# A change to a kernel

A Trainium2 kernel in Tile. Each change is traced through the code before it is run; then its result is given, and at the end why.

## The inputs

From the reference program:

~~~python
D_MODEL = 1024
BATCH = 1
SEQ = 512
DEPTH = 2
N_MIXERS = 4
D_FF = 2816
NORM_EPS = 1e-6
N_SUBLAYERS = 3
N_ADA = 3 * N_SUBLAYERS
POOL_WINDOWS = (2, 4, 8, 16)
POOL_GROUP = D_MODEL // len(POOL_WINDOWS)
POOL_MAX_W = max(POOL_WINDOWS)
FOX_HEADS = 16
FOX_HEAD_DIM = D_MODEL // FOX_HEADS
FOX_BLOCK = 128
S5_GROUP = 16
S5_GROUPS = D_MODEL // S5_GROUP
S5_STATE = 64
S5_DT_MIN = 1e-3
S5_DT_MAX = 1e-1
CONV_WIDTH = 3
LAYERS_PER_MIXER = tuple(len(range(m, DEPTH, N_MIXERS)) for m in range(N_MIXERS))
HEAD_DIM = 64
A_HEADS = 8
B_HEADS = 4
DILATED_CONFIGS = ((128, 1), (512, 4), (2048, 16))
MAX_WINDOW = 2048
Q_BLOCK = 128
A_WIDTH = A_HEADS * HEAD_DIM
B_QK_WIDTH = B_HEADS * 2 * HEAD_DIM
B_V_WIDTH = B_HEADS * 2 * HEAD_DIM
ATTN_IN = 3 * A_WIDTH + 2 * B_QK_WIDTH + B_V_WIDTH
ATTN_OUT = A_WIDTH + B_V_WIDTH
ATTN_SPLITS = (A_WIDTH, 2 * A_WIDTH, 3 * A_WIDTH, 3 * A_WIDTH + B_QK_WIDTH, 3 * A_WIDTH + 2 * B_QK_WIDTH)
LRU_WIDTH = D_MODEL
LRU_BLOCKS = 8
def setup_inputs(seed=0):
    out = dict(first_inputs(seed))
    for name, value in second_inputs(seed + 1).items():
        if name != "x":
            out[name + "_2"] = value
    return out
def setup_inputs(seed=0):
    import zlib
    import numpy as np
    out = dict(_drawn_inputs(seed))
    spreads = {}
    factors = {'norm_g': 3.893,
     'pool_scale': 3.228,
     'fox_q_gain': 8.0,
     'fox_k_gain': 8.0,
     'attn_norm_2': 3.626,
     'a_q_norm_2': 32.708,
     'a_k_norm_2': 40.372,
     'b_q_norm_2': 7.292,
     'b_k_norm_2': 7.352,
     'b_sub_norm_2': 157.857,
     'b_lam_q1_2': 32.448,
     'b_lam_k1_2': 200.0,
     'rec_norm_2': 20.439,
     'rec_conv_b_2': 13.783,
     'rec_gate_a_b_2': 58.646,
     'rec_gate_x_b_2': 57.278,
     'ffn_norm_2': 18.45,
     'ffn_conv_b_2': 31.924}
    for name, (base, spread) in spreads.items():
        noise = np.random.default_rng([zlib.crc32(name.encode()), seed]).standard_normal(out[name].shape)
        drawn = base * np.exp(spread * noise) if base else spread * noise
        out[name] = __import__('jax').numpy.asarray(drawn.astype(out[name].dtype))
    for name, factor in factors.items():
        out[name] = (out[name] * factor).astype(out[name].dtype)
    return out
~~~

## The kernel

This version passes the check below. Parts that the changes do not touch are left out, as marked.

~~~python
import math
import numpy as np
import concourse.bass as bass
from concourse import mybir
F32 = mybir.dt.float32
F32R = mybir.dt.float32r
I32 = mybir.dt.int32
AF = mybir.ActivationFunctionType
ALU = mybir.AluOpType
AX = mybir.AxisListType
P = 128
S = 512
NT = S // P
D = 1024
KD = D // P
EPS = 1e-6
NEG = -1e30
DFF = 2816
FDIM = 3072
CH = 8
NCHUNK = 501
FULL = [(0, S)]
HALVES = [(0, 256), (256, 512)]
VECS = [("ada_b", 144), ("norm_g", 48), ("pool_scale", 8), ("attn_norm_2", 8), ("rec_norm_2", 8),
# ... lines 25 to 28 left out
VOFF = {}
# ... lines 30 to 33 left out
NV = _o
def f32(ap):
    return ap.bitcast(F32)
class Net:
    def __init__(self, tc, ins, out, pools):
        self.tc, self.nc, self.i, self.out = tc, tc.nc, ins, out
        self.con, self.wp, self.act, self.sm, self.ps, self.dr = pools
        self.order = []
        self.cur = None
        self.ada_q = []
        self.n = 0
    def name(self, s):
        self.n += 1
        return f"{s}_{self.n}"
    def slot(self, dt=F32, w=512, s="a"):
        return self.act.tile([P, w], dt, tag="act", name=self.name(s))
    def small(self, w, s="s"):
        return self.sm.tile([P, w], F32, tag=f"sm{w}", name=self.name(s))
    def bank(self, tag, s="ps"):
        return self.ps.tile([P, 512], F32, tag=tag, name=self.name(s))
    def vec(self, name, k=0, n=1):
        o = VOFF[name] + k
        return self.vecs[:, o:o + n]
    def weight(self, *desc):
        nc = self.nc
        n = len(self.order)
        c, k = divmod(n, CH)
        if k == 0:
            with self.tc.high_priority(offset=PRE):
                raw = self.wp.tile([P, CH * P], F32, tag="raw", name=self.name("raw"), bufs=RAWB)
                h = self.wp.tile([P, CH * P], F32R, tag="wh", name=self.name("wh"), bufs=WB)
                l = self.wp.tile([P, CH * P], F32R, tag="wl", name=self.name("wl"), bufs=WB)
                nc.sync.dma_start(raw, self.i["wstream"][c])
                nc.scalar.activation(h, raw, AF.Copy)
                nc.vector.tensor_tensor(l, raw, f32(h), ALU.subtract)
            self.cur = (h, l)
            if self.ada_q:
                self.ada_tile(*self.ada_q.pop(0))
        self.order.append(desc)
        return self.cur[0][:, k * P:(k + 1) * P], self.cur[1][:, k * P:(k + 1) * P]
    def weight2(self, descs):
        for d in descs:
            self.weight(*d)
        k = (len(self.order) - 1) % CH - 1
        return self.cur[0][:, k * P:(k + 2) * P], self.cur[1][:, k * P:(k + 2) * P]
    def mm3(self, out, w, x, start, stop):
        mm = self.nc.tensor.matmul
        mm(out, w[0], x[0], start=start, stop=False)
        mm(out, w[0], x[1], start=False, stop=False)
        mm(out, w[1], x[0], start=False, stop=stop)
    def split(self, y, h, l, hbias=None):
        self.nc.scalar.activation(h, y, AF.Copy)
        self.nc.vector.tensor_tensor(l, y, f32(h), ALU.subtract)
    def ada_tile(self, l, s, comp, k):
        nc = self.nc
        col = (l * 9 + s * 3 + comp) * KD + k
        raw = self.wp.tile([P, D], F32, tag="raw", name=self.name("raw"), bufs=RAWB)
        nc.sync.dma_start(raw, self.i["ada_t"][l, ((s * 3 + comp) * KD + k) * P:((s * 3 + comp) * KD + k + 1) * P, :])
        nc.vector.tensor_tensor_reduce(raw, raw, self.cond, 1.0, self.vec("ada_b", col), ALU.mult, ALU.add,
                                       self.mod[:, col:col + 1])
    def ada_need(self, l, s, comps):
        for comp in comps:
            for k in range(KD):
                self.ada_q.append((l, s, comp, k))
    def ada_flush(self):
        while self.ada_q:
            self.ada_tile(*self.ada_q.pop(0))
    def modcols(self, l, s, comp):
        o = (l * 9 + s * 3 + comp) * KD
        return self.mod[:, o:o + KD]
    def adaln_cols(self, l, s):
        a = self.small(KD, "ada_a")
        self.nc.vector.scalar_tensor_tensor(a, self.modcols(l, s, 1), 1.0, self.vec("norm_g", (l * 3 + s) * KD, KD),
                                            ALU.add, ALU.mult)
        return a, self.modcols(l, s, 0)
    def gate_cols(self, l, s, half):
        c = self.small(KD, "coef")
        nc = self.nc
        if half:
            nc.vector.tensor_scalar(c, self.modcols(l, s, 2), 0.5, 0.5, ALU.mult, ALU.add)
        else:
            nc.vector.tensor_scalar(c, self.modcols(l, s, 2), 1.0, None, ALU.add)
        return c
    def rstd(self, ss, w, n):
        nc = self.nc
        v, y, t = self.small(w, "v"), self.small(w, "y"), self.small(w, "t")
        nc.vector.tensor_scalar(v, ss, 1.0 / n, EPS, ALU.mult, ALU.add)
        nc.vector.tensor_scalar(y.bitcast(I32), v.bitcast(I32), -0.5, 1597463007, ALU.mult, ALU.add)
        for _ in range(3):
            nc.vector.tensor_tensor(t, y, y, ALU.mult)
            nc.vector.scalar_tensor_tensor(t, t, -0.5, v, ALU.mult, ALU.mult)
            nc.vector.scalar_tensor_tensor(y, t, 1.5, y, ALU.add, ALU.mult)
        return y
    def square(self, m, t0, t1, late):
        nc = self.nc
        if m == 0:
            if t0 == 0:
                self.acc = self.slot(s="acc")
            nc.scalar.activation(self.acc[:, t0:t1], self.x[:, 0, t0:t1], AF.Square)
            return
        sq = self.slot(s="sq")
        nc.scalar.activation(sq[:, :t1 - t0], self.x[:, m, t0:t1], AF.Square)
        eng = nc.vector if late else nc.gpsimd
        eng.tensor_tensor(self.acc[:, t0:t1], self.acc[:, t0:t1], sq[:, :t1 - t0], ALU.add)
    def norm(self, gain, shift, split=True):
        nc = self.nc
        hs = [self.slot(F32R, s="hn") for _ in range(KD)] if split else None
        ls = [self.slot(F32R, s="ln") for _ in range(KD)] if split else None
        ys = [self.slot(s="yn") for _ in range(KD)]
        for t0, t1 in HALVES:
# ... lines 144 to 153 left out
            for k in range(KD):
# ... lines 155 to 163 left out
                else:
                    nc.scalar.activation(h, y, AF.Identity, bias=shift[:, k:k + 1])
                    nc.vector.scalar_tensor_tensor(l, y, shift[:, k:k + 1], f32(h), ALU.add, ALU.subtract)
        return list(zip(hs, ls)) if split else ys
    def residual(self, m, t0, t1, ps, coef, final, late=False):
        nc = self.nc
        x = self.x[:, m, t0:t1]
        if coef is None:
            nc.vector.tensor_tensor(x, ps[:, t0:t1], x, ALU.add)
        else:
            nc.vector.scalar_tensor_tensor(x, ps[:, t0:t1], coef[:, m:m + 1], x, ALU.mult, ALU.add)
        if final == "norm":
            self.square(m, t0, t1, late)
        elif final == "out":
            nc.sync.dma_start(self.out[m][:, t0:t1], x)
    def project_out(self, xs, desc, coef, final):
        n = len(xs)
        tail = TAIL if final == "norm" else 0
        for m in range(KD - tail):
            ps = self.bank("mm")
            for k in range(n):
                self.mm3(ps, self.weight(*desc(k, m)), xs[k], k == 0, k == n - 1)
            self.residual(m, 0, S, ps, coef, final)
        if tail:
            ws = {m: [self.weight(*desc(k, m)) for k in range(n)] for m in range(KD - tail, KD)}
            pss = {m: self.bank("mm") for m in ws}
            for t0, t1 in HALVES:
                for m in ws:
                    for k in range(n):
                        self.mm3(pss[m][:, t0:t1], ws[m][k], (xs[k][0][:, t0:t1], xs[k][1][:, t0:t1]), k == 0, k == n - 1)
                    self.residual(m, t0, t1, pss[m], coef, final, late=True)
    def project(self, xs, descs, parts):
        pss = [self.bank("mm") for _ in descs]
        n = len(xs)
# ... lines 198 to 212 left out
        hn = self.norm(a, shift)
# ... lines 214 to 230 left out
    def pool(self):
# ... lines 232 to 234 left out
        coef = self.gate_cols(0, 1, False)
        nc.vector.tensor_tensor(coef, coef, self.vec("pool_scale", 0, KD), ALU.mult)
        xs = []
        for k in range(KD):
            w = 2 << (k // 2)
            cur, d = ys[k], 1
            while d < w:
# ... lines 242 to 244 left out
                eng.tensor_tensor(nxt[:, d:], cur[:, d:], cur[:, :S - d], ALU.add)
                cur, d = nxt, 2 * d
            nc.vector.tensor_tensor(cur[:, :w - 1], cur[:, :w - 1], self.rcnt[:, :w - 1], ALU.mult)
            nc.vector.tensor_tensor(cur[:, :w - 1], cur[:, :w - 1], ys[k][:, :w - 1], ALU.subtract)
            nc.vector.scalar_tensor_tensor(cur[:, w - 1:], cur[:, w - 1:], 1.0 / w, ys[k][:, w - 1:], ALU.mult, ALU.subtract)
            h, l = self.slot(F32R), self.slot(F32R)
            self.split(cur, h, l)
            xs.append((h, l))
        for m in range(KD):
            g, e = divmod(m, 2)
            ps = self.bank("mm")
            for k in range(2):
                self.mm3(ps, self.weight("pool_w", (0, g), k, e), xs[2 * g + k], k == 0, k == 1)
            self.residual(m, 0, S, ps, coef, "norm")
    def proj_tok(self, hn, desc):
        pss = [self.bank("mm") for _ in range(2)]
        mm = self.nc.tensor.matmul
        for k in range(KD):
            wh, wl = self.weight2(desc(k))
            for i in range(NT):
                o = pss[i // 2][:, (i % 2) * 256:(i % 2) * 256 + 256]
                xh, xl = hn[k][0][:, i * P:(i + 1) * P], hn[k][1][:, i * P:(i + 1) * P]
                mm(o, xh, wh, start=k == 0 and i % 2 == 0, stop=False)
                mm(o, xh, wl, start=False, stop=False)
                mm(o, xl, wh, start=False, stop=k == KD - 1 and i % 2 == 1)
        return pss
    def proj_v(self, hn, desc):
        vs = []
        for i, ps in enumerate(self.proj_tok(hn, desc)):
            v = self.slot(s="v")
            (self.nc.scalar.copy if i else self.nc.vector.tensor_copy)(v, ps)
            vs.append(v)
        return lambda j, c, w: vs[j // 2][:, (j % 2) * 256 + c:(j % 2) * 256 + c + w]
    def proj_qk(self, hn, desc, gq, gk):
        nc = self.nc
        raws = []
        ss = self.small(16, "ss")
        for b, ps in enumerate(self.proj_tok(hn, desc)):
            raw = self.slot(s="qk")
            nc.scalar.copy(raw, ps)
            sq = self.slot(s="sq")
            nc.gpsimd.tensor_tensor(sq, raw, raw, ALU.mult)
            nc.vector.tensor_reduce(ss[:, b * 8:(b + 1) * 8], sq.rearrange("p (h e)->p h e", e=64), AX.X, ALU.add)
            raws.append(raw)
        r = self.rstd(ss, 16, 64)
        for b, raw in enumerate(raws):
            v = raw.rearrange("p (h e)->p h e", e=64)
            nc.vector.tensor_tensor(v, v, r[:, b * 8:(b + 1) * 8].unsqueeze(2).broadcast_to([P, 8, 64]), ALU.mult)
        out = []
        for b, g in ((0, gq), (1, gk)):
            t = self.bank("t")
            for i in range(NT):
                c = (i % 2) * 256 + b * P
                nc.tensor.transpose(t[:, i * P:(i + 1) * P], raws[i // 2][:, c:c + P], self.ident)
            h, l = self.slot(F32R, s="qkh"), self.slot(F32R, s="qkl")
            nc.scalar.activation(h, t, AF.Identity, scale=g)
            nc.vector.scalar_tensor_tensor(l, t, g, f32(h), ALU.mult, ALU.subtract)
            out.append((h, l))
        return out
    def scores(self, qk, j, bias):
        nc = self.nc
        q, k = qk
        o = 64 * j
        nmax, rs = self.small(4, "nmax"), self.small(4, "rs")
        ps = []
        for i in range(NT):
            n = P * (i + 1)
            s = self.bank("s", "score")
            qh, ql = (t[o:o + 64, i * P:(i + 1) * P] for t in q)
            kh, kl = (t[o:o + 64, :n] for t in k)
            nc.tensor.matmul(s[:, :n], qh, kh, start=True, stop=False)
            nc.tensor.matmul(s[:, :n], qh, kl, start=False, stop=False)
            nc.tensor.matmul(s[:, :n], ql, kh, start=False, stop=True)
            p = self.slot(s="p")
            init = 3e38
            for c, b in bias(i):
                w = b.shape[1]
                nc.vector.tensor_tensor_reduce(p[:, c:c + w], s[:, c:c + w], b, -1.0, init, ALU.add, ALU.min,
                                               nmax[:, i:i + 1])
                init = nmax[:, i:i + 1]
            nc.scalar.activation(p[:, :n], p[:, :n], AF.Exp, bias=nmax[:, i:i + 1], scale=-1.0,
                                 accum_out=rs[:, i:i + 1])
            ps.append(p)
        return ps, rs
    def values(self, ps, v, o):
        nc = self.nc
        pts = []
        for j in range(NT):
            t = self.bank("t", "pt")
            for i in range(j, NT):
                nc.tensor.transpose(t[:, (i - j) * P:(i - j + 1) * P], ps[i][:, j * P:(j + 1) * P], self.ident)
            pt = self.slot(s="pt")
            n = (NT - j) * P
            (nc.scalar.copy if j % 2 else nc.vector.tensor_copy)(pt[:, :n], t[:, :n])
            pts.append(pt)
        for i in range(NT):
            for j in range(i + 1):
                nc.tensor.matmul(o(i), pts[j][:, (i - j) * P:(i - j + 1) * P], v(j), start=j == 0, stop=j == i)
    def out_pair(self, ot):
        nc = self.nc
        t = self.bank("t")
        for i in range(NT):
            nc.tensor.transpose(t[:, i * P:(i + 1) * P], ot[:, i * P:(i + 1) * P], self.ident)
        h, l = self.slot(F32R, s="oh"), self.slot(F32R, s="ol")
        nc.scalar.copy(h, t)
        nc.vector.tensor_tensor(l, t, f32(h), ALU.subtract)
        return h, l
    def plain_pair(self, qk, bias2, v):
        nc = self.nc
        o = self.bank("o")
        ov = o.rearrange("p (i h e)->p i h e", i=NT, h=2)
        rc = self.small(8, "rc")
        rcv = rc.rearrange("p (i h)->p i h", h=2)
        for hh in range(2):
            ps, rs = self.scores(qk, hh, bias2[hh])
            nc.vector.reciprocal(rcv[:, :, hh], rs)
            self.values(ps, lambda t, hh=hh: v(t, hh), lambda i, hh=hh: ov[:, i, hh, :])
        ot = self.slot(s="ot")
        nc.vector.tensor_tensor(ot.rearrange("p (g e)->p g e", e=64), o.rearrange("p (g e)->p g e", e=64),
                                rc.unsqueeze(2).broadcast_to([P, 8, 64]), ALU.mult)
        return ot
    def fox(self):
        nc = self.nc
        a, shift = self.adaln_cols(1, 1)
        hn = self.norm(a, shift)
        gq = self.small(1, "gq")
        nc.vector.tensor_scalar(gq, self.vec("fox_q_gain"), 0.125, None, ALU.mult)
        gk = self.vec("fox_k_gain")
        W = "fox_w_in"
        pf = self.bank("mm")
        for k in range(KD):
            self.mm3(pf, self.weight(W, (0,), k, 24), hn[k], k == 0, k == KD - 1)
        z, e, mn = self.slot(), self.slot(), self.slot()
        nh = 16
        nc.scalar.activation(z[:nh], pf[:nh], AF.Identity, bias=self.vec("fox_b_f")[:nh])
        nc.scalar.activation(e[:nh], z[:nh], AF.Abs)
        nc.scalar.activation(e[:nh], e[:nh], AF.Exp, scale=-1.0)
        nc.scalar.activation(e[:nh], e[:nh], AF.Ln, bias=1.0)
        nc.vector.tensor_scalar(mn[:nh], z[:nh], 0.0, None, ALU.min)
        nc.vector.tensor_tensor(e[:nh], e[:nh], mn[:nh], ALU.subtract)
        cum = self.slot(s="cum")
        nc.vector.tensor_tensor_scan(cum[:nh], self.ones_row[:nh], e[:nh], 0.0, ALU.mult, ALU.add)
        cumd = self.dr.tile([nh, S], F32, tag="cum", name=self.name("cumd"))
        nc.sync.dma_start(cumd, cum[:nh])
        ots = []
        for p in range(8):
            if p % 2 == 0:
                v = self.proj_v(hn, lambda k: [(W, (0,), k, 16 + p), (W, (0,), k, 17 + p)])
            t = self.proj_qk(hn, lambda k: [(W, (0,), k, p), (W, (0,), k, 8 + p)], gq, gk)
            biases = []
            for hh in range(2):
                head = 2 * p + hh
                b = self.slot(s="fb")
                nc.sync.dma_start(b, cumd[head:head + 1, :].broadcast_to([P, S]))
                bt = self.slot(s="fbt")
                nc.gpsimd.tensor_tensor(bt.rearrange("p (i e)->p i e", i=NT), b.rearrange("p (i e)->p i e", i=NT),
                                        self.tri.unsqueeze(1).broadcast_to([P, NT, P]), ALU.add)
                def bias(i, b=b, bt=bt):
                    d = (i * P, bt[:, i * P:(i + 1) * P])
                    return [(0, b[:, :i * P]), d] if i else [d]
                biases.append(bias)
            c0 = (p % 2) * P
            ots.append(self.plain_pair(t, biases, lambda j, hh, v=v, c0=c0: v(j, c0 + hh * 64, 64)))
        outs = [self.out_pair(ot) for ot in ots]
        coef = self.gate_cols(1, 1, False)
        self.project_out(outs, lambda k, m: ("fox_w_o", (0,), k, m), coef, "norm")
    def toeplitz(self, h):
        b = self.slot(s="tb")
        self.nc.sync.dma_start(b, self.i["toep"][h])
        return lambda i: [(0, b[:, S - P * (i + 1):])]
    def hybrid(self):
        nc = self.nc
        hn = self.norm(self.vec("attn_norm_2", 0, KD), None)
        W = "attn_w_in_2"
        gs = {}
        for n in "ab":
            g = self.small(1, "gq")
            nc.vector.tensor_scalar(g, self.vec(f"{n}_q_norm_2"), 0.125, None, ALU.mult)
            gs[n] = (g, self.vec(f"{n}_k_norm_2"))
        lv = self.lamv
        ls = self.small(4, "lam")
        junk = self.slot()
        for t in range(2):
            nc.vector.tensor_tensor_reduce(junk[:, :64], lv[:, 128 * t:128 * t + 64], lv[:, 128 * t + 64:128 * t + 128],
                                           1.0, 0.0, ALU.mult, ALU.add, ls[:, t:t + 1])
        nc.scalar.activation(ls[:, :2], ls[:, :2], AF.Exp)
        nlam = self.small(1, "nlam")
        lam_init = 0.8 - 0.6 * math.exp(-0.3 * 0)
        nc.vector.tensor_tensor(nlam, ls[:, 1:2], ls[:, 0:1], ALU.subtract)
        nc.vector.tensor_scalar(nlam, nlam, -lam_init, None, ALU.add)
        ots = []
        for p in range(4):
            if p % 2 == 0:
                v = self.proj_v(hn, lambda k: [(W, (0,), k, 8 + p), (W, (0,), k, 9 + p)])
            t = self.proj_qk(hn, lambda k: [(W, (0,), k, p), (W, (0,), k, 4 + p)], *gs["a"])
            biases = [self.toeplitz(2 * p + hh) for hh in range(2)]
            c0 = (p % 2) * P
            ots.append(self.plain_pair(t, biases, lambda j, hh, v=v, c0=c0: v(j, c0 + hh * 64, 64)))
        for h in range(4):
            if h % 2 == 0:
                v = self.proj_v(hn, lambda k: [(W, (0,), k, 20 + h), (W, (0,), k, 21 + h)])
            t = self.proj_qk(hn, lambda k: [(W, (0,), k, 12 + h), (W, (0,), k, 16 + h)], *gs["b"])
            bias = self.toeplitz(8 + h)
            p0, r0 = self.scores(t, 0, bias)
            p1, r1 = self.scores(t, 1, bias)
            mix, rc = self.small(4, "mix"), self.small(4, "rc")
            nc.vector.reciprocal(mix, r1)
            nc.vector.scalar_tensor_tensor(mix, r0, nlam, mix, ALU.mult, ALU.mult)
            nc.vector.reciprocal(rc, r0)
            for i in range(NT):
                n = P * (i + 1)
                nc.vector.scalar_tensor_tensor(p0[i][:, :n], p1[i][:, :n], mix[:, i:i + 1], p0[i][:, :n], ALU.mult, ALU.add)
            o = self.bank("o")
            c0 = (h % 2) * P
            self.values(p0, lambda j, v=v, c0=c0: v(j, c0, P), lambda i: o[:, i * P:(i + 1) * P])
            ot, sq = self.slot(s="ot"), self.slot(s="osq")
            o3, ot3 = (u.rearrange("p (i e)->p i e", i=NT) for u in (o, ot))
            nc.vector.tensor_tensor(ot3, o3, rc.unsqueeze(2).broadcast_to([P, NT, P]), ALU.mult)
            nc.gpsimd.tensor_tensor(sq, ot, ot, ALU.mult)
            ss = self.small(4, "oss")
            nc.vector.tensor_reduce(ss, sq.rearrange("p (i e)->p i e", i=NT), AX.X, ALU.add)
            r = self.rstd(ss, 4, 2 * 64)
            nc.vector.tensor_tensor(ot3, ot3, r.unsqueeze(2).broadcast_to([P, NT, P]), ALU.mult)
            nc.vector.scalar_tensor_tensor(ot3, ot3, 1.0 - lam_init, self.bsub.unsqueeze(1).broadcast_to([P, NT, P]),
                                           ALU.mult, ALU.mult)
            ots.append(ot)
        outs = [self.out_pair(ot) for ot in ots]
        self.project_out(outs, lambda k, m: ("attn_w_out_2", (0,), k, m), None, "norm")
    def conv_into(self, c, ps, wname, w0, stride, width, bias, k):
        nc = self.nc
        tap = lambda t: self.vec(wname, w0 + t * stride + k)
        nc.scalar.activation(c, ps, AF.Identity, bias=bias, scale=tap(width - 1))
        for s in range(1, width):
            nc.vector.scalar_tensor_tensor(c[:, s:], ps[:, :S - s], tap(width - 1 - s), c[:, s:], ALU.mult, ALU.add)
    def conv_ffn(self, l):
        nc = self.nc
        hn = self.norm(self.vec("ffn_norm_2", l * KD, KD), None)
        nj = FDIM // P
        groups = [range(0, 12), range(12, nj)]
        for gi, g in enumerate(groups):
            hid = []
            for j in g:
# ... lines 487 to 506 left out
        nc.scalar.activation(e, e, AF.Exp, scale=-1.0)
# ... lines 508 to 520 left out
    def recurrent(self):
# ... lines 522 to 524 left out
        hn = self.norm(self.vec("rec_norm_2", 0, KD), None)
        W = "rec_w_in_2"
# ... lines 527 to 551 left out
        aa, last = [], sig
# ... lines 553 to 561 left out
        outs = []
# ... lines 563 to 575 left out
    def load(self):
        nc, i, con = self.nc, self.i, self.con
        self.cond = con.tile([P, D], F32, name="cond")
        nc.sync.dma_start(self.cond, i["c"].broadcast_to([P, D]))
        nc.scalar.activation(self.cond, self.cond, AF.Silu)
        self.x = con.tile([P, KD, S], F32, name="xres")
        for k in range(KD):
            nc.sync.dma_start(self.x[:, k, :], i["xt"][k])
        self.vecs = con.tile([P, NV], F32, name="vecs")
        nc.sync.dma_start(self.vecs, i["vecs"])
        self.ident = con.tile([P, P], F32, name="ident")
        nc.sync.dma_start(self.ident, i["ident"])
        self.tri = con.tile([P, P], F32, name="tri")
        nc.sync.dma_start(self.tri, i["tri"])
        self.rcnt = con.tile([P, 16], F32, name="rcnt")
        nc.sync.dma_start(self.rcnt, i["rcnt"])
        self.lamv = con.tile([P, 256], F32, name="lamv")
        nc.sync.dma_start(self.lamv, i["lamv"].broadcast_to([P, 256]))
        self.bsub = con.tile([P, P], F32, name="bsub")
        nc.sync.dma_start(self.bsub, i["b_sub_norm"].broadcast_to([P, P]))
        self.mod = con.tile([P, 144], F32, name="mod")
        self.ones = con.tile([P, 1], F32, name="ones")
        nc.vector.memset(self.ones, 1.0)
        self.ones_row = con.tile([16, S], F32, name="ones_row")
# ... lines 600 to 627 left out
PRE = 300
MMB = 3
TB = 2
RAWB = 4
WB = 5
ACTB = 58
TAIL = 1
HEAD = 1
def build(tc, ins, out):
    with tc.tile_pool(name="con", bufs=1) as con, \
            tc.tile_pool(name="wp", bufs=4) as wp, \
            tc.tile_pool(name="act", bufs=ACTB) as act, \
            tc.tile_pool(name="sm", bufs=10) as sm, \
            tc.tile_pool(name="dr", bufs=1, space=bass.MemoryType.DRAM) as dr, \
            tc.tile_pool(name="pmm", bufs=MMB, space=bass.MemoryType.PSUM) as pmm, \
            tc.tile_pool(name="paux", bufs=2, space=bass.MemoryType.PSUM) as paux, \
            tc.tile_pool(name="pt", bufs=TB, space=bass.MemoryType.PSUM) as pt, \
            tc.tile_pool(name="po", bufs=1, space=bass.MemoryType.PSUM) as po:
        class Banks:
            def tile(self, shape, dt, tag, name):
                return {"mm": pmm, "s": paux, "t": pt, "o": po}[tag].tile(shape, dt, tag=tag, name=name)
        net = Net(tc, ins, out, (con, wp, act, sm, Banks(), dr))
        net.go()
        assert len(net.order) == NCHUNK * CH, len(net.order)
    return net.order
def cols(v):
    v = np.asarray(v).reshape(-1, P)
    return v.T
# ... lines 656 to 661 left out
    toep = []
# ... lines 663 to 666 left out
    tri = np.where(np.arange(P)[:, None] >= np.arange(P)[None, :], 0.0, NEG)
    rcnt = np.broadcast_to(1.0 / np.arange(1, 17), (P, 16))
    f = lambda a: np.ascontiguousarray(a, dtype=np.float32)
    return dict(toep=f(np.stack(toep)), tri=f(tri), rcnt=f(rcnt), ident=np.eye(P, dtype=np.float32))
SHAPES = dict(wstream=(NCHUNK, P, CH * P), ada_t=(2, 9 * D, D), xt=(KD, P, S), c=(1, D), vecs=(P, NV),
              lamv=(1, 256), b_sub_norm=(1, P), toep=(12, P, S), tri=(P, P), rcnt=(P, 16), ident=(P, P))
def pack(inputs, order):
    a = {k: np.asarray(v) for k, v in inputs.items()}
    f = np.ascontiguousarray
# ... lines 676 to 680 left out
    vec = np.zeros((P, NV), np.float32)
# ... lines 682 to 696 left out
def kernel(**inputs):
# ... lines 698 to 701 left out
    ins = {k: nc.dram_tensor(f"in_{k}_dram", s, F32, kind="ExternalInput").ap() for k, s in SHAPES.items()}
    out = nc.dram_tensor("out_0_dram", (KD, P, S), F32, kind="ExternalOutput").ap()
    with tile.TileContext(nc) as tc:
        order = build(tc, ins, out)
# ... lines 706 to 710 left out
~~~

## The check

Each version is built for the chip and then run in the instruction-level simulator with its race detector on. The run must end, and the outputs must be finite and agree with the reference within bounds. A version can fail by a data race, a semaphore race, a deadlock, NaN or inf, wrong values, a read of memory that it has not written, or a refusal by the build. The simulator fills memory that was never written with NaN and refuses most reads of bytes that still belong to an earlier tile. Tile gives a tile its slot at its first write; tiles of one tag take their slots in the order in which the code first writes them, while other ready work may be reordered; a deadlock over slots is found when the kernel is built.

## Change 1, to the kernel above

~~~diff
--- before.py
+++ after.py
@@ -176,10 +176,10 @@
             self.square(m, t0, t1, late)
         elif final == "out":
             nc.sync.dma_start(self.out[m][:, t0:t1], x)
-    def project_out(self, xs, desc, coef, final):
+    def project_out(self, xs, desc, coef, final, m0=0):
         n = len(xs)
         tail = TAIL if final == "norm" else 0
-        for m in range(KD - tail):
+        for m in range(m0, KD - tail):
             ps = self.bank("mm")
             for k in range(n):
                 self.mm3(ps, self.weight(*desc(k, m)), xs[k], k == 0, k == n - 1)
@@ -256,42 +256,65 @@
             for k in range(2):
                 self.mm3(ps, self.weight("pool_w", (0, g), k, e), xs[2 * g + k], k == 0, k == 1)
             self.residual(m, 0, S, ps, coef, "norm")
-    def proj_tok(self, hn, desc):
-        pss = [self.bank("mm") for _ in range(2)]
+    @staticmethod
+    def weave(main, fill):
+        tm, tf = sum(c for c, _ in main) or 1.0, sum(c for c, _ in fill)
+        dm = df = 0.0
+        k = 0
+        for c, fn in main:
+            fn()
+            dm += c
+            while k < len(fill) and df + 0.5 * fill[k][0] <= tf * dm / tm:
+                df += fill[k][0]
+                fill[k][1]()
+                k += 1
+        for _, fn in fill[k:]:
+            fn()
+    def proj_units(self, hn, desc, done):
+        pss = []
         mm = self.nc.tensor.matmul
-        for k in range(KD):
-            wh, wl = self.weight2(desc(k))
-            for i in range(NT):
-                o = pss[i // 2][:, (i % 2) * 256:(i % 2) * 256 + 256]
+        cur = {}
+        def unit(k, b):
+            if k == 0:
+                pss.append(self.bank("mm"))
+            if b == 0:
+                cur["w"] = self.weight2(desc(k))
+            wh, wl = cur["w"]
+            for i in (2 * b, 2 * b + 1):
+                o = pss[b][:, (i % 2) * 256:(i % 2) * 256 + 256]
                 xh, xl = hn[k][0][:, i * P:(i + 1) * P], hn[k][1][:, i * P:(i + 1) * P]
                 mm(o, xh, wh, start=k == 0 and i % 2 == 0, stop=False)
                 mm(o, xh, wl, start=False, stop=False)
                 mm(o, xl, wh, start=False, stop=k == KD - 1 and i % 2 == 1)
-        return pss
-    def proj_v(self, hn, desc):
-        vs = []
-        for i, ps in enumerate(self.proj_tok(hn, desc)):
-            v = self.slot(s="v")
-            (self.nc.scalar.copy if i else self.nc.vector.tensor_copy)(v, ps)
-            vs.append(v)
-        return lambda j, c, w: vs[j // 2][:, (j % 2) * 256 + c:(j % 2) * 256 + c + w]
-    def proj_qk(self, hn, desc, gq, gk):
+            if k == KD - 1 and b == 1:
+                done(pss)
+        return [(0.65, lambda k=k, b=b: unit(k, b)) for k in range(KD) for b in range(2)]
+    def v_units(self, hn, desc, out):
+        def done(pss):
+            vs = []
+            for i, ps in enumerate(pss):
+                v = self.slot(s="v")
+                (self.nc.scalar.copy if i else self.nc.vector.tensor_copy)(v, ps)
+                vs.append(v)
+            out.append(lambda j, c, w: vs[j // 2][:, (j % 2) * 256 + c:(j % 2) * 256 + c + w])
+        return self.proj_units(hn, desc, done)
+    def qk_units(self, hn, desc, gq, gk, out):
         nc = self.nc
         raws = []
-        ss = self.small(16, "ss")
-        for b, ps in enumerate(self.proj_tok(hn, desc)):
-            raw = self.slot(s="qk")
-            nc.scalar.copy(raw, ps)
-            sq = self.slot(s="sq")
-            nc.gpsimd.tensor_tensor(sq, raw, raw, ALU.mult)
-            nc.vector.tensor_reduce(ss[:, b * 8:(b + 1) * 8], sq.rearrange("p (h e)->p h e", e=64), AX.X, ALU.add)
-            raws.append(raw)
-        r = self.rstd(ss, 16, 64)
-        for b, raw in enumerate(raws):
-            v = raw.rearrange("p (h e)->p h e", e=64)
-            nc.vector.tensor_tensor(v, v, r[:, b * 8:(b + 1) * 8].unsqueeze(2).broadcast_to([P, 8, 64]), ALU.mult)
-        out = []
-        for b, g in ((0, gq), (1, gk)):
+        def done(pss):
+            ss = self.small(16, "ss")
+            for b, ps in enumerate(pss):
+                raw = self.slot(s="qk")
+                nc.scalar.copy(raw, ps)
+                sq = self.slot(s="sq")
+                nc.gpsimd.tensor_tensor(sq, raw, raw, ALU.mult)
+                nc.vector.tensor_reduce(ss[:, b * 8:(b + 1) * 8], sq.rearrange("p (h e)->p h e", e=64), AX.X, ALU.add)
+                raws.append(raw)
+            r = self.rstd(ss, 16, 64)
+            for b, raw in enumerate(raws):
+                v = raw.rearrange("p (h e)->p h e", e=64)
+                nc.vector.tensor_tensor(v, v, r[:, b * 8:(b + 1) * 8].unsqueeze(2).broadcast_to([P, 8, 64]), ALU.mult)
+        def turn(b, g):
             t = self.bank("t")
             for i in range(NT):
                 c = (i % 2) * 256 + b * P
@@ -300,14 +323,16 @@
             nc.scalar.activation(h, t, AF.Identity, scale=g)
             nc.vector.scalar_tensor_tensor(l, t, g, f32(h), ALU.mult, ALU.subtract)
             out.append((h, l))
-        return out
-    def scores(self, qk, j, bias):
-        nc = self.nc
-        q, k = qk
+        return self.proj_units(hn, desc, done), [(0.43, lambda: turn(0, gq)), (0.43, lambda: turn(1, gk))]
+    def score_units(self, qk, j, bias, ps, nrs):
+        nc = self.nc
         o = 64 * j
-        nmax, rs = self.small(4, "nmax"), self.small(4, "rs")
-        ps = []
-        for i in range(NT):
+        def unit(i):
+            q, k = qk
+            if i == 0:
+                nrs.append(self.small(4, "nmax"))
+                nrs.append(self.small(4, "rs"))
+            nmax, rs = nrs
             n = P * (i + 1)
             s = self.bank("s", "score")
             qh, ql = (t[o:o + 64, i * P:(i + 1) * P] for t in q)
@@ -325,11 +350,13 @@
             nc.scalar.activation(p[:, :n], p[:, :n], AF.Exp, bias=nmax[:, i:i + 1], scale=-1.0,
                                  accum_out=rs[:, i:i + 1])
             ps.append(p)
-        return ps, rs
-    def values(self, ps, v, o):
+        return [(0.17 * (i + 1), lambda i=i: unit(i)) for i in range(NT)]
+    def value_units(self, ps, v, o, first, last):
         nc = self.nc
         pts = []
-        for j in range(NT):
+        def turn(j):
+            if j == 0:
+                first()
             t = self.bank("t", "pt")
             for i in range(j, NT):
                 nc.tensor.transpose(t[:, (i - j) * P:(i - j + 1) * P], ps[i][:, j * P:(j + 1) * P], self.ident)
@@ -337,32 +364,116 @@
             n = (NT - j) * P
             (nc.scalar.copy if j % 2 else nc.vector.tensor_copy)(pt[:, :n], t[:, :n])
             pts.append(pt)
-        for i in range(NT):
+        def unit(i):
             for j in range(i + 1):
                 nc.tensor.matmul(o(i), pts[j][:, (i - j) * P:(i - j + 1) * P], v(j), start=j == 0, stop=j == i)
-    def out_pair(self, ot):
-        nc = self.nc
-        t = self.bank("t")
-        for i in range(NT):
-            nc.tensor.transpose(t[:, i * P:(i + 1) * P], ot[:, i * P:(i + 1) * P], self.ident)
-        h, l = self.slot(F32R, s="oh"), self.slot(F32R, s="ol")
-        nc.scalar.copy(h, t)
-        nc.vector.tensor_tensor(l, t, f32(h), ALU.subtract)
-        return h, l
-    def plain_pair(self, qk, bias2, v):
-        nc = self.nc
-        o = self.bank("o")
-        ov = o.rearrange("p (i h e)->p i h e", i=NT, h=2)
-        rc = self.small(8, "rc")
-        rcv = rc.rearrange("p (i h)->p i h", h=2)
+            if i == NT - 1:
+                last()
+        return ([(0.11 * (NT - j), lambda j=j: turn(j)) for j in range(NT)]
+                + [(0.21 * (i + 1), lambda i=i: unit(i)) for i in range(NT)])
+    def out_units(self, ot, outs):
+        def unit():
+            t = self.bank("t")
+            for i in range(NT):
+                self.nc.tensor.transpose(t[:, i * P:(i + 1) * P], ot[:, i * P:(i + 1) * P], self.ident)
+            h, l = self.slot(F32R, s="oh"), self.slot(F32R, s="ol")
+            self.nc.scalar.copy(h, t)
+            self.nc.vector.tensor_tensor(l, t, f32(h), ALU.subtract)
+            outs.append((h, l))
+        return [(0.43, unit)]
+    def plain_pair(self, qk, bias2, v, ots):
+        nc = self.nc
+        st = {}
+        heads = []
         for hh in range(2):
-            ps, rs = self.scores(qk, hh, bias2[hh])
-            nc.vector.reciprocal(rcv[:, :, hh], rs)
-            self.values(ps, lambda t, hh=hh: v(t, hh), lambda i, hh=hh: ov[:, i, hh, :])
-        ot = self.slot(s="ot")
-        nc.vector.tensor_tensor(ot.rearrange("p (g e)->p g e", e=64), o.rearrange("p (g e)->p g e", e=64),
-                                rc.unsqueeze(2).broadcast_to([P, 8, 64]), ALU.mult)
-        return ot
+            ps, nrs = [], []
+            def first(hh=hh, nrs=nrs):
+                if hh == 0:
+                    st["o"] = self.bank("o")
+                    st["rc"] = self.small(8, "rc")
+                nc.vector.reciprocal(st["rc"].rearrange("p (i h)->p i h", h=2)[:, :, hh], nrs[1])
+            def last(hh=hh):
+                if hh == 0:
+                    return
+                ot = self.slot(s="ot")
+                nc.vector.tensor_tensor(ot.rearrange("p (g e)->p g e", e=64), st["o"].rearrange("p (g e)->p g e", e=64),
+                                        st["rc"].unsqueeze(2).broadcast_to([P, 8, 64]), ALU.mult)
+                ots.append(ot)
+            heads.append((self.score_units(qk, hh, lambda i, hh=hh: bias2()[hh](i), ps, nrs),
+                          self.value_units(ps, lambda j, hh=hh: v(j, hh),
+                                           lambda i, hh=hh: st["o"].rearrange("p (i h e)->p i h e", i=NT, h=2)[:, i, hh, :],
+                                           first, last)))
+        return heads
+    def diff_head(self, qk, bias, v, nlam, lam_init, ots):
+        nc = self.nc
+        p0, p1, n0, n1 = [], [], [], []
+        st = {}
+        def first():
+            mix, rc = self.small(4, "mix"), self.small(4, "rc")
+            nc.vector.reciprocal(mix, n1[1])
+            nc.vector.scalar_tensor_tensor(mix, n0[1], nlam, mix, ALU.mult, ALU.mult)
+            nc.vector.reciprocal(rc, n0[1])
+            for i in range(NT):
+                n = P * (i + 1)
+                nc.vector.scalar_tensor_tensor(p0[i][:, :n], p1[i][:, :n], mix[:, i:i + 1], p0[i][:, :n], ALU.mult, ALU.add)
+            st["o"], st["rc"] = self.bank("o"), rc
+        def last():
+            ot, sq = self.slot(s="ot"), self.slot(s="osq")
+            o3, ot3 = (u.rearrange("p (i e)->p i e", i=NT) for u in (st["o"], ot))
+            nc.vector.tensor_tensor(ot3, o3, st["rc"].unsqueeze(2).broadcast_to([P, NT, P]), ALU.mult)
+            nc.gpsimd.tensor_tensor(sq, ot, ot, ALU.mult)
+            ss = self.small(4, "oss")
+            nc.vector.tensor_reduce(ss, sq.rearrange("p (i e)->p i e", i=NT), AX.X, ALU.add)
+            r = self.rstd(ss, 4, 2 * 64)
+            nc.vector.tensor_tensor(ot3, ot3, r.unsqueeze(2).broadcast_to([P, NT, P]), ALU.mult)
+            nc.vector.scalar_tensor_tensor(ot3, ot3, 1.0 - lam_init, self.bsub.unsqueeze(1).broadcast_to([P, NT, P]),
+                                           ALU.mult, ALU.mult)
+            ots.append(ot)
+        s0, s1 = self.score_units(qk, 0, lambda i: bias()(i), p0, n0), self.score_units(qk, 1, lambda i: bias()(i), p1, n1)
+        return [(s0 + s1, self.value_units(p0, v, lambda i: st["o"][:, i * P:(i + 1) * P], first, last))]
+    def attend(self, pairs, extra, wo):
+        n = len(pairs)
+        ots = []
+        heads = [p["heads"](ots) for p in pairs]
+        tv = []
+        qp, qt = pairs[0]["qk"]
+        self.weave(qp + extra + (pairs[0]["v"] or []) + qt, [])
+        vpend = []
+        outs = []
+        for p in range(n):
+            fill = []
+            if p + 1 < n:
+                qp, qt = pairs[p + 1]["qk"]
+                fill += qp
+                if pairs[p + 1]["v"]:
+                    vpend = vpend + pairs[p + 1]["v"]
+                    fill += vpend
+                    vpend = []
+                elif p + 2 < n and pairs[p + 2]["v"]:
+                    u = pairs[p + 2]["v"]
+                    fill += u[:8]
+                    pairs[p + 2]["v"] = u[8:]
+                fill += qt
+            main = []
+            for su, vu in heads[p]:
+                if len(su) == 4:
+                    order = [(su, 0), (tv, 0), (su, 1), (tv, 1), (su, 2), (tv, 2), (tv, 3), (su, 3), (tv, 4), (tv, 5), (tv, 6), (tv, 7)]
+                else:
+                    order = [x for i in range(8) for x in ((su, i), (tv, i))]
+                main += [l[i] for l, i in order if i < len(l)]
+                tv = vu
+            if p + 1 == n:
+                head = [u for i in range(n - 2) for u in [(0.43, lambda i=i: self.out_units(ots[i], outs)[0][1]())]]
+                units, rest = wo(outs)
+                allf = head + units
+                cut = len(allf) * 2 // 3
+                self.weave(main, allf[:cut])
+                main = tv
+                fill = allf[cut:]
+            self.weave(main, fill)
+        for i in range(n - 2, n):
+            self.out_units(ots[i], outs)[0][1]()
+        rest(outs)
     def fox(self):
         nc = self.nc
         a, shift = self.adaln_cols(1, 1)
@@ -371,43 +482,65 @@
         nc.vector.tensor_scalar(gq, self.vec("fox_q_gain"), 0.125, None, ALU.mult)
         gk = self.vec("fox_k_gain")
         W = "fox_w_in"
-        pf = self.bank("mm")
-        for k in range(KD):
-            self.mm3(pf, self.weight(W, (0,), k, 24), hn[k], k == 0, k == KD - 1)
-        z, e, mn = self.slot(), self.slot(), self.slot()
         nh = 16
-        nc.scalar.activation(z[:nh], pf[:nh], AF.Identity, bias=self.vec("fox_b_f")[:nh])
-        nc.scalar.activation(e[:nh], z[:nh], AF.Abs)
-        nc.scalar.activation(e[:nh], e[:nh], AF.Exp, scale=-1.0)
-        nc.scalar.activation(e[:nh], e[:nh], AF.Ln, bias=1.0)
-        nc.vector.tensor_scalar(mn[:nh], z[:nh], 0.0, None, ALU.min)
-        nc.vector.tensor_tensor(e[:nh], e[:nh], mn[:nh], ALU.subtract)
-        cum = self.slot(s="cum")
-        nc.vector.tensor_tensor_scan(cum[:nh], self.ones_row[:nh], e[:nh], 0.0, ALU.mult, ALU.add)
-        cumd = self.dr.tile([nh, S], F32, tag="cum", name=self.name("cumd"))
-        nc.sync.dma_start(cumd, cum[:nh])
-        ots = []
+        st = {}
+        def gate():
+            pf = self.bank("mm")
+            for k in range(KD):
+                self.mm3(pf, self.weight(W, (0,), k, 24), hn[k], k == 0, k == KD - 1)
+            z, e, mn = self.slot(), self.slot(), self.slot()
+            nc.scalar.activation(z[:nh], pf[:nh], AF.Identity, bias=self.vec("fox_b_f")[:nh])
+            nc.scalar.activation(e[:nh], z[:nh], AF.Abs)
+            nc.scalar.activation(e[:nh], e[:nh], AF.Exp, scale=-1.0)
+            nc.scalar.activation(e[:nh], e[:nh], AF.Ln, bias=1.0)
+            nc.vector.tensor_scalar(mn[:nh], z[:nh], 0.0, None, ALU.min)
+            nc.vector.tensor_tensor(e[:nh], e[:nh], mn[:nh], ALU.subtract)
+            cum = self.slot(s="cum")
+            nc.vector.tensor_tensor_scan(cum[:nh], self.ones_row[:nh], e[:nh], 0.0, ALU.mult, ALU.add)
+            st["cum"] = self.dr.tile([nh, S], F32, tag="cum", name=self.name("cumd"))
+            nc.sync.dma_start(st["cum"], cum[:nh])
+        def biases(p):
+            if ("b", p) not in st:
+                st["b", p] = []
+                for head in (2 * p, 2 * p + 1):
+                    b = self.slot(s="fb")
+                    nc.sync.dma_start(b, st["cum"][head:head + 1, :].broadcast_to([P, S]))
+                    bt = self.slot(s="fbt")
+                    nc.gpsimd.tensor_tensor(bt.rearrange("p (i e)->p i e", i=NT), b.rearrange("p (i e)->p i e", i=NT),
+                                            self.tri.unsqueeze(1).broadcast_to([P, NT, P]), ALU.add)
+                    def bias(i, b=b, bt=bt):
+                        d = (i * P, bt[:, i * P:(i + 1) * P])
+                        return [(0, b[:, :i * P]), d] if i else [d]
+                    st["b", p].append(bias)
+            return st["b", p]
+        pairs = []
+        vout = []
         for p in range(8):
+            qk = []
+            d = dict(v=None)
             if p % 2 == 0:
-                v = self.proj_v(hn, lambda k: [(W, (0,), k, 16 + p), (W, (0,), k, 17 + p)])
-            t = self.proj_qk(hn, lambda k: [(W, (0,), k, p), (W, (0,), k, 8 + p)], gq, gk)
-            biases = []
-            for hh in range(2):
-                head = 2 * p + hh
-                b = self.slot(s="fb")
-                nc.sync.dma_start(b, cumd[head:head + 1, :].broadcast_to([P, S]))
-                bt = self.slot(s="fbt")
-                nc.gpsimd.tensor_tensor(bt.rearrange("p (i e)->p i e", i=NT), b.rearrange("p (i e)->p i e", i=NT),
-                                        self.tri.unsqueeze(1).broadcast_to([P, NT, P]), ALU.add)
-                def bias(i, b=b, bt=bt):
-                    d = (i * P, bt[:, i * P:(i + 1) * P])
-                    return [(0, b[:, :i * P]), d] if i else [d]
-                biases.append(bias)
-            c0 = (p % 2) * P
-            ots.append(self.plain_pair(t, biases, lambda j, hh, v=v, c0=c0: v(j, c0 + hh * 64, 64)))
-        outs = [self.out_pair(ot) for ot in ots]
+                d["v"] = self.v_units(hn, lambda k, p=p: [(W, (0,), k, 16 + p), (W, (0,), k, 17 + p)], vout)
+            d["qk"] = self.qk_units(hn, lambda k, p=p: [(W, (0,), k, p), (W, (0,), k, 8 + p)], gq, gk, qk)
+            d["heads"] = lambda ots, p=p, qk=qk: self.plain_pair(
+                qk, lambda: biases(p), lambda j, hh: vout[p // 2](j, (p % 2) * P + hh * 64, 64), ots)
+            pairs.append(d)
         coef = self.gate_cols(1, 1, False)
-        self.project_out(outs, lambda k, m: ("fox_w_o", (0,), k, m), coef, "norm")
+        with self.tc.manual_schedule(engines={self.nc.tensor.engine}):
+            self.attend(pairs, [(5.2, gate)], lambda outs: self.wo_units(outs, ("fox_w_o", (0,)), coef))
+    def wo_units(self, outs, w, coef):
+        early = 6
+        pss = {}
+        def unit(m, k):
+            if k == 0:
+                pss[m] = self.bank("mm")
+            self.mm3(pss[m], self.weight(*w, k, m), outs[k], k == 0, k == KD - 1)
+        def rest(outs):
+            for m in range(3):
+                for k in range(early, KD):
+                    unit(m, k)
+                self.residual(m, 0, S, pss[m], coef, "norm")
+            self.project_out(outs, lambda k, m: (*w, k, m), coef, "norm", m0=3)
+        return [(0.65, lambda m=m, k=k: unit(m, k)) for m in range(3) for k in range(early)], rest
     def toeplitz(self, h):
         b = self.slot(s="tb")
         self.nc.sync.dma_start(b, self.i["toep"][h])
@@ -432,44 +565,32 @@
         lam_init = 0.8 - 0.6 * math.exp(-0.3 * 0)
         nc.vector.tensor_tensor(nlam, ls[:, 1:2], ls[:, 0:1], ALU.subtract)
         nc.vector.tensor_scalar(nlam, nlam, -lam_init, None, ALU.add)
-        ots = []
-        for p in range(4):
+        st = {}
+        def toep(h):
+            if h not in st:
+                st[h] = self.toeplitz(h)
+            return st[h]
+        pairs = []
+        vout = []
+        for p in range(8):
+            qk = []
+            d = dict(v=None)
+            b = p >= 4
+            e = p % 4
             if p % 2 == 0:
-                v = self.proj_v(hn, lambda k: [(W, (0,), k, 8 + p), (W, (0,), k, 9 + p)])
-            t = self.proj_qk(hn, lambda k: [(W, (0,), k, p), (W, (0,), k, 4 + p)], *gs["a"])
-            biases = [self.toeplitz(2 * p + hh) for hh in range(2)]
-            c0 = (p % 2) * P
-            ots.append(self.plain_pair(t, biases, lambda j, hh, v=v, c0=c0: v(j, c0 + hh * 64, 64)))
-        for h in range(4):
-            if h % 2 == 0:
-                v = self.proj_v(hn, lambda k: [(W, (0,), k, 20 + h), (W, (0,), k, 21 + h)])
-            t = self.proj_qk(hn, lambda k: [(W, (0,), k, 12 + h), (W, (0,), k, 16 + h)], *gs["b"])
-            bias = self.toeplitz(8 + h)
-            p0, r0 = self.scores(t, 0, bias)
-            p1, r1 = self.scores(t, 1, bias)
-            mix, rc = self.small(4, "mix"), self.small(4, "rc")
-            nc.vector.reciprocal(mix, r1)
-            nc.vector.scalar_tensor_tensor(mix, r0, nlam, mix, ALU.mult, ALU.mult)
-            nc.vector.reciprocal(rc, r0)
-            for i in range(NT):
-                n = P * (i + 1)
-                nc.vector.scalar_tensor_tensor(p0[i][:, :n], p1[i][:, :n], mix[:, i:i + 1], p0[i][:, :n], ALU.mult, ALU.add)
-            o = self.bank("o")
-            c0 = (h % 2) * P
-            self.values(p0, lambda j, v=v, c0=c0: v(j, c0, P), lambda i: o[:, i * P:(i + 1) * P])
-            ot, sq = self.slot(s="ot"), self.slot(s="osq")
-            o3, ot3 = (u.rearrange("p (i e)->p i e", i=NT) for u in (o, ot))
-            nc.vector.tensor_tensor(ot3, o3, rc.unsqueeze(2).broadcast_to([P, NT, P]), ALU.mult)
-            nc.gpsimd.tensor_tensor(sq, ot, ot, ALU.mult)
-            ss = self.small(4, "oss")
-            nc.vector.tensor_reduce(ss, sq.rearrange("p (i e)->p i e", i=NT), AX.X, ALU.add)
-            r = self.rstd(ss, 4, 2 * 64)
-            nc.vector.tensor_tensor(ot3, ot3, r.unsqueeze(2).broadcast_to([P, NT, P]), ALU.mult)
-            nc.vector.scalar_tensor_tensor(ot3, ot3, 1.0 - lam_init, self.bsub.unsqueeze(1).broadcast_to([P, NT, P]),
-                                           ALU.mult, ALU.mult)
-            ots.append(ot)
-        outs = [self.out_pair(ot) for ot in ots]
-        self.project_out(outs, lambda k, m: ("attn_w_out_2", (0,), k, m), None, "norm")
+                v0 = (20 if b else 8) + e
+                d["v"] = self.v_units(hn, lambda k, v0=v0: [(W, (0,), k, v0), (W, (0,), k, v0 + 1)], vout)
+            q0, k0 = (12 + e, 16 + e) if b else (e, 4 + e)
+            d["qk"] = self.qk_units(hn, lambda k, q0=q0, k0=k0: [(W, (0,), k, q0), (W, (0,), k, k0)], *gs["b" if b else "a"], qk)
+            if b:
+                d["heads"] = lambda ots, p=p, qk=qk, e=e: self.diff_head(
+                    qk, lambda: toep(8 + e), lambda j: vout[p // 2](j, (p % 2) * P, P), nlam, lam_init, ots)
+            else:
+                d["heads"] = lambda ots, p=p, qk=qk: self.plain_pair(
+                    qk, lambda: [toep(2 * p), toep(2 * p + 1)], lambda j, hh: vout[p // 2](j, (p % 2) * P + hh * 64, 64), ots)
+            pairs.append(d)
+        with self.tc.manual_schedule(engines={self.nc.tensor.engine}):
+            self.attend(pairs, [], lambda outs: self.wo_units(outs, ("attn_w_out_2", (0,)), None))
     def conv_into(self, c, ps, wname, w0, stride, width, bias, k):
         nc = self.nc
         tap = lambda t: self.vec(wname, w0 + t * stride + k)
~~~

### Trace

1. Hunks in order.
 - `project_out` gains `m0`, which starts the non-tail loop later.
 - `weave` is new. It emits a `main` list with a `fill` list in proportion to cost; each list keeps its own order.
 - `proj_tok`, `proj_v` and `proj_qk` become `proj_units`, `v_units` and `qk_units`. They touch tags `mm`, `act`, `sm16`, `t` and the weight chunks.
 - `scores` and `values` become unit lists (tags `s`, `t`, `o`, `act`, `sm4`).
 - `out_pair`, `plain_pair` and the second half of `hybrid` become `out_units`, `plain_pair` and `diff_head`.
 - `attend` is new. It orders projections of later pairs against attention of the current one.
 - `fox` and `hybrid` now call `attend` under `manual_schedule(engines={tensor})`, and `wo_units` holds three `mm` banks.
 - Constants are untouched: `MMB = 3`, `TB = 2`, `paux` 2, `po` 1, which is all 8 PSUM banks.

2. `project_out(..., m0=3)`: with `final == "norm"`, `tail` is 1. The first loop runs m = 3, 4, 5, 6 and the tail handles m = 7. `wo_units` covers m = 0, 1, 2. All eight columns are written once, and the weights are 18 + 6 + 32 + 8 = 64, the old count.

3. Do weight pairs still sit inside one chunk? `weight2` takes `k = (len(self.order) - 1) % CH - 1`, so a pair must not cross from one chunk into the next, and one that begins at an even position does not. In `attend` the first list is `qp + extra + v + qt`: 16 weights, then the gate's 8 singles, then 16. Later fills, up to p = 6, consist of whole pairs. `u[:8]` is eight units, i.e. k = 0..3 with b = 0, 1, so a pair is not cut. `cur["w"]` is set at b == 0 and used at b == 1, and no main unit calls `weight`. Even alignment holds if it held before; the count entering `fox` comes from unchanged code.

4. Are closures filled before use? `score_units.unit` unpacks `q, k = qk` when called; `qk` is filled by the two `turn` units in `qt`. For pair 0 these are in the first weave; for pair p + 1 they close the fill of step p, and `weave` drains `fill[k:]` before returning. `nrs` is filled at i == 0, and `first` reads `nrs[1]` a head later. `vout[p // 2]` is appended by `done` at k = 7, b = 1. For pair 2 that is in the fill of p = 1, before its value units. The names hold up.

5. Are the outputs ready in the last step? At p = 7 the `head` list uses `ots[0..5]`. `ots[5]` is appended when the last head of pair 5 finishes, which is emitted as `tv` during p = 6. So no index error there. `wo` units read `outs[0..5]`, which `head` appends first.

6. How many `mm` banks are live at once? `proj_units` takes a bank at `k == 0` for each of b = 0 and b = 1, and the readers that release both are emitted only by `done(pss)` at k = 7, b = 1. So a projection in progress holds two of the three banks. Is a projection ever suspended?

7. First weave: qk of pair 0 (two banks, drained by `raw` copies), gate (one bank), v of pair 0 (two banks). Each completes before the next needs more than remains, so this part moves.

8. p = 0: `pairs[1]["v"]` is None, so the `elif` runs, as `pairs[2]["v"]` has 16 units. The fill is the qk of pair 1 (16 units), then `u[:8]`, then `qt`. `pairs[2]["v"] = u[8:]`. After the qk of pair 1 has been copied out, the v of pair 2 takes two banks, call them A and B, and runs k = 0, 1, 2, 3. It stops there with open accumulation (`stop` only at `k == KD - 1`). A and B stay held, and their copies are not yet emitted.

9. p = 1: `fill += qp` adds the qk of pair 2 first. Then `pairs[2]["v"]` is truthy (eight units left), so `vpend` follows it. The order on TensorE is therefore qk of pair 2 first, and v of pair 2, k = 4..7, after all 16 of its units. The qk unit (0, 0) takes the third bank, C. The qk unit (0, 1) does `pss.append(self.bank("mm"))` and its first matmul needs a fourth bank, where `MMB` gives three.

10. What could free one? A and B are released after the `done` copies of v pair 2, which need its matmuls at k = 4..7. C is released after its own qk pair 2 copy, which needs the eight units with b = 0, seven of them written behind the one that is waiting. The main units woven in use `s`, `t` and `o` banks and free no `mm` bank.

11. Could the remaining v matmuls be moved ahead? Their operands `hn` and the weights do not depend on the blocked matmul, so a scheduler free to reorder TensorE might run them. But both callers wrap `attend` in `manual_schedule(engines={self.nc.tensor.engine})`, which by its name and argument keeps TensorE in the written order. The v matmuls then sit behind the qk matmul that waits for their bank: a cycle. The Trainium skill gives PSUM eight banks of 2 KiB per partition; each `[P, 512]` F32 tile is exactly one and the pools already take all eight, so no spare exists.

12. Remaining places. The last step holds `pss[0..2]` in three `mm` banks while no other projection is running; `rest` finishes m = 0 before `project_out` asks for a new one, so that part closes. The `o` bank is asked for in `first`, after the previous head's `last` has emitted its reader, so that closes too. In `proj_units` the `start` flag is set only for the first i of each bank, and b = 0 and b = 1 use different banks, so the skill's rule on two groups in one bank is kept.

13. Weighing: operands, names, weight order and accumulation flags hold. The suspended v projection at p = 0 in `fox` leaves one `mm` bank for a qk projection that needs two, with the releasing work placed behind it on TensorE. This is met on any schedule that keeps that engine's order, and a cycle over slots is found at the build. The forecast is a deadlock; its one soft point is the exact meaning of `manual_schedule`.

Verdict before the run: it deadlocks (chance of passing: 6 in 100).

### Result

The version deadlocked.

~~~text
DeadlockException: Deadlock detected!
Tile wh_1602_9533 (needed by I-9536, InstActivation from kernel.py::67) is waiting for a slot of tag 'wh' of pool 'wp' (bufs=5); all of that tag's slots are held by wh_1489_8947, wh_1505_9044, wh_1531_9175, wh_1559_9304, wh_1575_9401.
Tile raw_1698_10015 (needed by I-10018, InstDMACopy from kernel.py::66) is waiting for a slot of tag 'raw' of pool 'wp' (bufs=4); all of that tag's slots are held by raw_1601_9532, raw_1628_9658, raw_1644_9755, raw_1670_9886.
Tile ps_1491_8958 (needed by I-8959, InstMatmult from kernel.py::286) is waiting for a slot of tag 'mm' of pool 'pmm' (bufs=3); all of that tag's slots are held by ps_1466_8836, ps_1470_8850, ps_1487_8945.
If the tiles on a line above must be live at the same time, raise bufs= for their tag or give some of them another tag.
  line 825, in kernel: with tile.TileContext(nc) as tc:
~~~

## Trying a fix

Step 9 found it, with steps 10 and 11: the `mm` line fits `ps_1466_8836` and `ps_1470_8850` as banks A and B, `ps_1487_8945` as C and `ps_1491_8958` as the refused fourth. The `wh` and `raw` lines are the weight loads backed up behind that matmul.

~~~diff
--- before.py
+++ after.py
@@ -448,5 +448,5 @@
                 if pairs[p + 1]["v"]:
                     vpend = vpend + pairs[p + 1]["v"]
-                    fill += vpend
+                    fill = vpend + fill
                     vpend = []
                 elif p + 2 < n and pairs[p + 2]["v"]:
~~~

At odd p the eight left v units now run before `qp`, so `done` copies A and B out before the qk projection asks for two banks; at even p the suspended v starts after qk is copied. The split and weaving stay. Weight pairs stay whole. The finished v tiles live longer: a count gives about 54 of 58 `act` slots in the later `hybrid` steps, with `sm4` at about 9 of 10. A miscounted slot or an unprinted line is the remaining risk. Chance of passing: 87 in 100.

The patched version passed the check.

The pass confirms that emitting the left v units before `qp` closes the cycle over `mm` banks and that no second fault of the build or the run was behind it; the patched version was not run on a chip. It does not prove the counts of 54 and 9. The patch cures the fault. It keeps the v projection split over two steps, and gives up only the place of its second half behind `qp`. Emitting each v projection whole would also serve.

## Why change 1 failed

The rule is slot counting, from the code and the message: a new request for a tag that finds every slot held must not stand ahead of the work that frees one of them on an engine kept in written order. Before the change `proj_tok` ran all its matmuls in one call, and `proj_v` or `proj_qk` emitted the copies out of both banks before any other projection asked for one.

On a chip. The build stops while the instructions are being ordered, so no program exists and nothing reaches a chip.

The trace in hindsight. Steps 6, 8, 9 and 10 decided it, and they hold. The recounts agree: 18 + 6 + 32 + 8 = 64 weights in step 2, and banks 3 + 2 + 2 + 1 = 8 in step 1.

Step 11 rested on the meaning of `manual_schedule`, read from its name. The deadlock fits that reading, and so does the pass of the patched version, which changes only the order of the fill. Step 3 took the parity on entry to `fox` from unprinted code; the pass agrees with it. The stalls on `wh` and `raw` were not foreseen.

To carry over. When a change splits an accumulation into units and defers some of them, count the PSUM banks held by every group left open, and check that the units that release them do not have to wait for a request for the same tag that finds no bank free, as they do when they stand behind it on an engine kept in written order. A request for which a bank is free may stand ahead of them, as the one for bank C did.
